# A change to a kernel

A Trainium2 kernel in raw Bass. Each change is traced through the code before it is run; then its result is given, and at the end why.

## The inputs

From the reference program:

~~~python
D_MODEL = 2048
BATCH = 1
SEQ = 256
DEPTH = 1
N_MEM = 256
D_MIX = D_MODEL
GROUP_W = D_MIX // 4
GLA_HEADS = 4
GLA_DV = GROUP_W // GLA_HEADS
GLA_DK = GLA_DV // 2
GLA_QK = GLA_HEADS * GLA_DK
GLA_V = GLA_HEADS * GLA_DV
GLA_RANK = 16
GLA_GATE_NORM = 16.0
GLA_CHUNK = 64
FNET_GROUPS = 4
FNET_CH = GROUP_W // FNET_GROUPS
HY_W = GROUP_W
HY_ORDER = 2
HY_BANDS = 16
HY_EMB = 2 * HY_BANDS + 1
HY_FFN = 64
HY_DECAY_SLOW = -math.log(1e-2) / 1.5
HY_DECAY_FAST = -math.log(1e-2) / 0.3
SC_W = GROUP_W
SHORT_W = 3
IN_SPLITS = (GLA_QK, GLA_QK, GLA_V, GLA_V, 2 * GLA_RANK, GROUP_W, 3 * HY_W, 3 * SC_W)
D_IN = 2 * GLA_QK + 2 * GLA_V + 2 * GLA_RANK + GROUP_W + 3 * HY_W + 3 * SC_W
XA_HEADS = 4
XA_HD = D_MODEL // XA_HEADS
D_FF = ((8 * D_MODEL // 3 + 255) // 256) * 256
EPS = 1e-6
DEPTH_2 = 2
CHUNK = 64
Q_BLOCK = 128
N_A = DEPTH_2 // 2
N_B = DEPTH_2 - N_A
CONV_E = D_MODEL
CONV_WIDTH = 31
DIFF_HEADS = 8
DIFF_HEAD_DIM = 128
DIFF_V = DIFF_HEADS * 2 * DIFF_HEAD_DIM
def setup_inputs(seed=0):
    out = dict(first_inputs(seed))
    for name, value in second_inputs(seed + 1).items():
        if name != "x":
            out[name + "_2"] = value
    return out
def setup_inputs(seed=0):
    import zlib
    import numpy as np
    out = dict(_drawn_inputs(seed))
    spreads = {}
    factors = {'gla_gk_b': 4.565,
     'gla_norm_g': 8.0,
     'hy_ffn_b1': 8.0,
     'hy_ffn_b2': 7.66,
     'hy_sin_freq': 8.0,
     'grp_norm_g': 3.203,
     'mem_norm_g': 8.0,
     'a_norm_g_2': 4.831,
     'a_dw_b_2': 2.892,
     'a_ln_g_2': 6.014,
     'a_ln_b_2': 6.394,
     'kv_norm_g_2': 5.857,
     'k_norm_g_2': 8.0,
     'b_norm_g_2': 6.071,
     'b_q_norm_g_2': 8.0,
     'b_subln_g_2': 8.0}
    for name, (base, spread) in spreads.items():
        noise = np.random.default_rng([zlib.crc32(name.encode()), seed]).standard_normal(out[name].shape)
        drawn = base * np.exp(spread * noise) if base else spread * noise
        out[name] = __import__('jax').numpy.asarray(drawn.astype(out[name].dtype))
    for name, factor in factors.items():
        out[name] = (out[name] * factor).astype(out[name].dtype)
    return out
~~~

## The kernel

This version passes the check below. Parts that the changes do not touch are left out, as marked.

~~~python
import math
import numpy as np
import concourse.bass as bass
from concourse import mybir
F32 = mybir.dt.float32
F32R = mybir.dt.float32r
U32 = mybir.dt.uint32
AF = mybir.ActivationFunctionType
AL = mybir.AluOpType
AX = mybir.AxisListType
P = 128
T = 256
# ... lines 13 to 23 left out
GAINS = [
    ("norm", "norm_g", 48, 0, 0), ("mem", "mem_norm_g", 16, 0, 48), ("anorm", "a_norm_g_2", 16, 0, 64),
    ("kvn", "kv_norm_g_2", 16, 0, 80), ("bn", "b_norm_g_2", 16, 0, 96), ("lng", "a_ln_g_2", 16, 0, 112),
    ("lnb", "a_ln_b_2", 16, 1, 0), ("dwb", "a_dw_b_2", 16, 1, 16), ("gla", "gla_norm_g", 1, 1, 32),
    ("grp", "grp_norm_g", 12, 1, 33), ("kn", "k_norm_g_2", 1, 1, 45), ("qn", "b_q_norm_g_2", 1, 1, 46),
# ... lines 29 to 39 left out
    def done(self, kind, *key, by=1):
        self.count[kind] = self.count.get(kind, 0) + by
        if self.counting:
            assert not key or (kind,) + key not in self.at, (kind, key)
            self.at[(kind,) + key] = self.count[kind]
        return self.sem(kind), by
    def landed(self, kind, *key):
        return self.done(kind, *key, by=16)
    def of(self, kind, *key):
        return self.sem(kind), 1 if self.counting else self.at[(kind,) + key]
# ... lines 50 to 58 left out
class Engine:
    def __init__(self, e):
        self.e, self.seen = e, {}
    def wait_ge(self, sem, value):
        if self.seen.get(sem.name, 0) < value:
            self.seen[sem.name] = value
            self.e.wait_ge(sem, value)
# ... lines 66 to 81 left out
    def reduce(self, o, i, op, **kw):
        return self.e.tensor_reduce(o, i, AX.X, op, **kw)
# ... lines 84 to 93 left out
class Ring:
    def __init__(self, signals, banks):
        self.signals, self.banks, self.held, self.at = signals, banks, [], {}
    def take(self, key, freed_by):
        n = len(self.held)
        self.held.append(freed_by)
        self.at[key] = n % len(self.banks)
        free = self.held[n - len(self.banks)] if n >= len(self.banks) else None
        return self.ap(key), self.signals.of(*free) if free else (self.signals.sem("w_used"), 0)
# ... lines 103 to 112 left out
def build_program(nc, I, C, out):
    S = Signals(nc)
    done, landed, of, now = S.done, S.landed, S.of, S.now
# ... lines 116 to 124 left out
    TMP = at("TMP", 116, [1024])
# ... lines 126 to 170 left out
    EX, PT = TMP[:, 0:512], TMP[:, 512:1024]
# ... lines 172 to 188 left out
    MROW = TMP[0:1, 768:1024]
    banks = [nc.alloc_psum_tensor(f"ps{i}", [P, 512], F32) for i in range(8)]
    pairs = [(banks[0], banks[1]), (banks[2], banks[3])]
    pa, pb = Ring(S, banks[4:6]), Ring(S, banks[6:8])
    columns = {"free": 8}
    def cols(name, n):
        if name not in columns:
            columns[name] = ST[:, columns["free"]:columns["free"] + n]
            columns["free"] += n
            assert columns["free"] <= 256
        return columns[name]
# ... lines 200 to 203 left out
    def mixgain(k):
        return gain("gla") if k < 4 else gain("grp", k - 4)
    def diff_exps(n):
        a = GC[:, 2:4, :] if n % 2 == 0 else TMP[:, 0:512].rearrange("p (m c) -> p m c", m=2)
        return a
    def diff_turned(n):
        return GC[:, 4, :] if n % 2 == 0 else TMP[:, 512:768]
# ... lines 211 to 216 left out
    lam = cols("lam", 4)
    sg = cols("sg", 2)
    chunks, number = [], {}
    def plan(name, by, W, c0, w=512, r0=0, kt=16, order=None):
        number[name] = len(chunks)
        W = I[W]
        W = W[0] if len(W.shape) == 3 else W
        chunks.append((by, W, c0, w, r0, kt, order or list(range(0, kt, 4 if w == 512 else 16))))
    for name, by, c0, w in (("g", "act", 1024, 512), ("scb", "act", 3616, 512), ("hy0", "act", 2080, 512),
                            ("hy1", "act", 2592, 512), ("hy2", "act", 3104, 512), ("scc", "act", 4128, 512),
                            ("sch", "dve", 4640, 512), ("qk", "act", 0, 512), ("lr", "dve", 1536, 32),
# ... lines 228 to 234 stand in the diff
        plan(("xq", i), "act", "w_xq", i * 512)
    for i in range(4):
        plan(("xo", i), "act", "w_xo", i * 512)
    for a, b in ((0, 6), (6, 11)):
        for i in range(a, b):
            plan(("gate", i), "act", "w_gate_up", i * 512)
            plan(("up", i), "dve", "w_gate_up", DFF + i * 512)
        for i in range(4):
            plan(("down", a, i), "dve" if a == 0 else "act", "w_down", i * 512, r0=a * 512, kt=(b - a) * 4)
    for i in range(4):
        plan(("cb", i), "act", "a_w_in_2", D + i * 512)
        plan(("ca", i), "dve", "a_w_in_2", i * 512)
    for i in range(4):
        plan(("cz", i), "act", "a_w_in_2", 2 * D + i * 512)
    for i in range(4):
        plan(("co", i), "act", "a_w_out_2", i * 512)
    for i in range(4):
        plan(("dk", i), "dve", "w_kv_2", i * 512)
    for i in range(4):
        plan(("dv", i), "act", "w_kv_2", (4 + i) * 512)
    for i in range(4):
        plan(("dq", i), "dve", "b_w_in_2", i * 512)
    for i in range(4):
# ... lines 258 to 264 stand in the diff
            for name in names:
                _, W, c0, w, r0, kt, order = chunks[number[name]]
                per, ks = (4, 2) if w == 512 else (16, 16)
                k = order[m]
                src = W[r0 + k * P:r0 + (k + per) * P, c0:c0 + w].rearrange("(k p) c -> p k c", p=P)
                for j in range(per // ks):
                    ends[name] = len(halves) + 1
                    line.append((name, m * (per // ks) + j, (m + 1) * per == kt and (j + 1) * ks == per))
                    halves.append((len(pieces), j * ks * w, ks, w))
                pieces.append((src, per, w))
    for name in number:
        if name in TOGETHER:
            plan_pieces((name, TOGETHER[name]))
        elif name not in TOGETHER.values():
# ... lines 279 to 298 left out
    def evicted(name):
        by = chunks[number[name]][0]
        return of("evict_" + by, number[name])
    def evict(name):
        by = chunks[number[name]][0]
        return done("evict_" + by, number[name])
    def mixslice(i):
        return MIX[:, :, i * 512:(i + 1) * 512]
    def nat(buf):
        return lambda t, k: buf[:, t, k * P:(k + 1) * P]
    def heads(ap, c=128):
# ... lines 310 to 315 stand in the diff
    def put_each(name, j, steps):
        for n, step in enumerate(steps):
            if step:
                put(name, j + n, step)
    def ahead(h):
        return min(h + min(3, h // 2), len(halves) - 1)
    put("g", -1, ("x1T", 0))
    put_each("g", 0, [("x1T", k) for k in range(2, 16, 2)])
    put("g", 7, ("sine", 1))
    put_each("scb", 0, [("x1sq", 0), ("sine", 2), ("x1sq", 1), ("g_out",)])
    put_each("scb", 2, [("decay", 0), None, ("window", 0, 0), ("window", 0, 1), ("decay", 1), ("window", 1, 0)])
    put_each("scb", 5, [("filter", 0, 0), ("filter", 0, 1)])
    put_each("scb", 6, [("hf", 0, 0), ("hf", 0, 1)])
    put_each("hy0", 0, [("window", 1, 1), ("ED", 0, 1), ("spectrum", 0), ("combine", 0)])
    put("hy0", 0, ("ED", 0, 0))
    put_each("hy0", 4, [("filter", 1, 0), ("filter", 1, 1)])
    put_each("hy0", 5, [("hf", 1, 0), ("hf", 1, 1), ("ED", 1, 1)])
    put("hy0", 6, ("ED", 1, 0))
    put_each("hy1", 0, [("spectrum", 1), ("combine", 1)])
    put("hy1", 3, ("tables",))
    for n, i in (("hy1", 0), ("hy2", 1), ("scc", 2), ("qk", 3)):
        put_each(n, 3, [("short", i, s) for s in range(3)])
    put("scc", 0, ("fold", 0, 0))
    put("scc", 2, ("fold", 0, 1))
    put_each("scc", 6, [("back", 0, 0), ("back", 0, 1)])
    put("sch", 2, ("fold", 1, 0))
    put("sch", 4, ("fold", 1, 1))
    put("sch", 7, ("back", 1, 0))
    put_each("qk", 0, [("back", 1, 1), ("norm", 2), ("rdiag",), ("rows",)])
# ... lines 345 to 370 stand in the diff
    for h in range(4):
        n = ("xq", h + 1) if h < 3 else ("xo", 0)
        put(n, 0, ("qxT", h))
        for s, j in (("att", 1), ("attT", 3 if h < 3 else 2), (("atto", 0), 5 if h < 3 else 3), (("atto", 1), 6 if h < 3 else 4)):
            put(n, j, (s, h) if isinstance(s, str) else (s[0], h, s[1]))
    for i in range(4):
        n = ("xo", i + 1) if i < 3 else ("gate", 0)
        put_each(n, 0, [("x3T", 4 * i), ("x3T", 4 * i + 2)])
    for i in range(11):
        put(("down", 0, 0) if i == 5 else ("down", 6, 0) if i == 10 else ("gate", i + 1), 0, ("ffT", i))
    for i in range(4):
        n = ("down", 6, i + 1) if i < 3 else ("cb", 0)
        put_each(n, 0, [("x4T", 4 * i), ("x4T", 4 * i + 2)])
    put_each(("cb", 0), 2, [("x4scale", 0), ("x4scale", 1), ("x4sq", 0), ("x4sq", 1), ("x4r",)])
    conv_slots = [(n, i) for i in range(4) for n in ("cb", "ca")] + [("cz", i) for i in range(4)]
    conv_slots = [(n, j) for n in conv_slots for j in range(8)]
    START, PACE = 18, 9.1
    def conv_put(slot, *steps):
        put(*conv_slots[int(slot)], *steps)
# ... lines 390 to 397 left out
        conv_put(pair_end(q), ("centre", q) if q > 1 else ("copy", q))
        if q < 6:
            conv_put(max(pair_end(q) + 1, 16 * ((q + 2) // 2) + 18), ("tap0", q + 2))
    conv_put(pair_end(1) + 1, ("provisional",))
    conv_put(pair_end(1) + 2, ("centre", 0), ("centre", 1))
    conv_put(pair_end(1) + 4, ("square", 0), ("square", 1), ("add", 1))
    for q in range(2, 7):
        conv_put(pair_end(q) + 1, ("square", q))
        conv_put(pair_end(q) + 2, ("add", q))
    for i in range(3):
        conv_put(8 * i + 73, ("zT", i))
# ... lines 409 to 415 stand in the diff
    out_put(94, ("normal", 1), ("gate_z", 0), ("y_hi", 0), ("y_lo", 0))
    out_put(95, ("silu_y", 1), ("gate_z", 1), ("y_hi", 1), ("y_lo", 1))
    out_put(97, ("zT", 3))
    for q in range(2, 8):
        out_put(92 + 2 * q, ("normal", q), ("silu_y", q))
        out_put(93 + 2 * q, ("gate_z", q), ("y_hi", q), ("y_lo", q))
    put_each(("co", 1), 6, [("x5T", 0), ("x5T", 2)])
    for i in range(1, 4):
        n = ("co", i + 1) if i < 3 else ("dk", 0)
        put_each(n, 0, [("x5T", 4 * i), ("x5T", 4 * i + 2)])
    put_each(("dk", 0), 2, [("x5bT", k) for k in range(0, 12, 2)])
    put_each(("dk", 1), 0, [("x5bT", 12), ("x5bT", 14)])
    for i in range(4):
        put(("dk", i + 1) if i < 3 else ("dv", 0), 3, ("dkT", i))
    diff_slots = [(("dq", i), j) for i in range(4) for j in range(8)] + [(("dz", i), j) for i in range(4) for j in range(8)]
    diff_slots += [(("do", 0), j) for j in range(8)]
    def diff_put(slot, *steps):
        put(*diff_slots[slot], *steps)
# ... lines 434 to 437 left out
        for lag, what in ((7, "dscale"), (6, "dsquare"), (5, "do"), (4, "dcopy"), (3, "dt"), (2, "dp"), (1, "dexp"), (0, "ds")):
# ... lines 439 to 445 left out
    def pe_program(engine):
        e = Engine(engine)
        def turn(key, freed_by, src):
            b, free = pa.take(key, freed_by)
# ... lines 450 to 454 left out
        def turn_nat(stage, k, buf):
            turn((stage, k), ("T_lo", stage, k), lambda t, j: buf[:, t, (k + j) * P:(k + j + 1) * P])
# ... lines 457 to 459 left out
        def filters(o, t):
            e.wait_ge(*of("sine", 2))
            e.wait_ge(*of("d_hw3", 0))
            for half in range(2):
                b, free = pa.take(("filter", o, t, half), ("filter", o, t, half))
# ... lines 465 to 468 left out
        def spectrum(o):
            e.wait_ge(*of("ED", o, 1))
            e.wait_ge(*of("d_fd", 2))
            for part, ring, kind in ((0, pa, "pa"), (1, pb, "pb")):
                for t in range(2):
                    b, free = ring.take(("spectrum", o, part, t), ("spectrum", o, part))
# ... lines 475 to 477 left out
        def fold(o, a):
            ring, kind = (pa, "pa") if a == 0 else (pb, "pb")
            e.wait_ge(*(of("short", 0, 2) if o == 0 else of("back", 0, 1)))
            for j in (a, 2 + a):
                b, free = ring.take(("fold", o, j), ("fold", o, a))
# ... lines 483 to 486 left out
        def back(o, t):
            b, free = pb.take(("back", o, t), ("back", o, t))
# ... lines 489 to 495 left out
        def gates(d):
            b, free = pa.take(("gates", d), ("gate_min", d))
# ... lines 498 to 502 left out
            i.then_inc(*done("pa", ("gates", d)))
        def scores(d):
            e.wait_ge(*of("decayed", d, "ks"))
            for par in range(2):
                b, free = pa.take(("scores", d, par), ("score", d, par))
# ... lines 508 to 515 left out
                i.then_inc(*done("pa", ("scores", d, par)))
        def states(d):
            order = (0, 1, 2) if d == 0 else (3, 2, 1)
            e.wait_ge(*of("kn", d))
            e.wait_ge(*evicted("v"))
            for par in range(2):
                b, free = pb.take(("states", d, par), ("state", d))
                e.wait_ge(*free)
                for h in range(4):
                    for n, c in enumerate(order):
# ... lines 526 to 530 left out
                i.then_inc(*done("pb", ("states", d, par)))
        def gla_out(s):
            b, free = pb.take(("glao", s), ("gla_scaled", s))
            e.wait_ge(*free)
            e.wait_ge(*of("state", 1))
            e.wait_ge(*of("score", 1, 1))
            groups = [[], []]
            for h in range(4):
                for c in (2 * s, 2 * s + 1):
                    half = slice((c % 2) * 64, (c % 2) * 64 + 64)
                    hp = slice((h % 2) * 64, (h % 2) * 64 + 64)
                    o = b[half, h * 128:(h + 1) * 128]
                    n = (h % 2) * T + ((h // 2) * 2 + c // 2) * 64
                    src = slice((h // 2) * T + c * 64, (h // 2) * T + c * 64 + 64)
                    v = VV[half, c // 2, h * 128:(h + 1) * 128]
                    groups[c % 2] += [(c % 2, o, SCORE[0][half, n:n + 64], v), (c % 2, o, SCORE[1][half, n:n + 64], v)]
                    if c > 0:
                        groups[h % 2].append((c % 2, o, QE[0][hp, src], STATE[0][hp, h // 2, c - 1, :]))
                    if c < 3:
                        groups[h % 2].append((c % 2, o, QE[1][hp, src], STATE[1][hp, h // 2, 2 - c, :]))
            begun = set()
            for c, o, l, r in groups[0]:
                i = e.matmul(o, l, r, c not in begun, False)
                begun.add(c)
            i.then_inc(*done("gla_group", s))
            e.wait_ge(*of("gla_group", s))
            for c, o, l, r in groups[1]:
                i = e.matmul(o, l, r, c not in begun, False)
# ... lines 559 to 568 stand in the diff
            for s in range(2):
                i = e.matmul(b[:, :], FU[:, s, g * 128:(g + 1) * 128], FC[:, s, :], s == 0, s == 1)
# ... lines 571 to 576 stand in the diff
                e.matmul(o, buf[:, s * P:(s + 1) * P], CC[:, 0, :], True, False)
                i = e.matmul(o, buf[:, T + s * P:T + (s + 1) * P], CC[:, 1, :], False, True)
            i.then_inc(*done("pb", ("fy", g)))
        def attend(h):
            b, free = pa.take(("att", h), ("att_exp", h))
            e.wait_ge(*free)
            e.wait_ge(*of("qxT", 4 * h + 2))
            e.wait_ge(*of("xkT", 14))
            for t in range(2):
                for j in range(4):
                    i = e.matmul(b[:, t * T:(t + 1) * T], QX[:, 4 * h + j, t * P:(t + 1) * P], XK[:, 4 * h + j, :], j == 0, j == 3)
            i.then_inc(*done("pa", ("att", h)))
        def attend_out(h, q):
            k = 4 * h + 2 * q
            b, free = pb.take(("atto", k), ("T_lo", "xo", k))
# ... lines 592 to 605 left out
        def stats_part():
            b, free = pa.take(("stats_part",), ("stats_part", 0))
# ... lines 608 to 610 left out
        def stats():
            b, free = pa.take(("stats",), ("variance", 2))
# ... lines 613 to 616 left out
        def stats_spread():
            b, free = pb.take(("statsT",), ("normalised", 7))
# ... lines 619 to 624 left out
            pb.take(("y",), ("T_lo", "y", 10))
        def diff_scores(n):
            h, t = n // 2, n % 2
            nk = P * (t + 1)
            b, free = pa.take(("ds", n), ("diff_exp", n))
# ... lines 630 to 639 left out
        def diff_turn(n):
            t = n % 2
            b, free = pa.take(("dt", n), ("diff_T", n))
# ... lines 643 to 647 left out
        def diff_out(n):
            h, t = n // 2, n % 2
            b, free = pb.take(("do", n), ("diff_o", n))
# ... lines 651 to 656 left out
        def step(what, *a):
            k = a[0] if a else None
            if what == "sine":
                b, free = pa.take(("sine", k), ("sine", k))
# ... lines 661 to 668 left out
            elif what == "spread":
                b, free = pa.take(("spread",), ("lambda", "all"))
# ... lines 671 to 673 left out
                e.matmul(b[:, 0:1], ONE[0:1, :], lam[0:1, 3:4], True, True).then_inc(*done("pa", ("spread",)))
# ... lines 675 to 686 left out
            elif what == "rows":
                b, free = pa.take(("rows",), ("rows", 0))
# ... lines 689 to 693 left out
            elif what == "gates":
                gates(k)
            elif what == "kn":
                e.wait_ge(*of("decayed", k, "kd"))
                turn(("kn", k), ("kn", k), lambda p_, s: KD[k][:, p_ * T + s * P:p_ * T + (s + 1) * P])
            elif what == "scores":
                scores(k)
            elif what == "states":
                states(k)
            elif what == "glao":
                gla_out(k)
            elif what == "fnet1":
                fnet1(k)
            elif what == "fnet2":
                fnet2(k)
            elif what == "mixT":
                e.wait_ge(*(of("gla_o", 1) if k < 4 else of("normed", k // 4)))
                turn_nat("mix", k, MIX)
# ... lines 712 to 722 left out
            elif what == "attT":
                e.wait_ge(*of("att_p", k))
                turn(("attT", k), ("att_T", k), lambda t, mt: EX[:, t * T + mt * P:t * T + (mt + 1) * P])
# ... lines 726 to 730 left out
            elif what == "ffT":
                e.wait_ge(*evicted(("up", k)))
                for q in (0, 2):
                    turn(("ff", 4 * k + q), ("T_lo", "ff", 4 * k + q), lambda t, j: AC[:, t, (q + j) * P:(q + j + 1) * P])
# ... lines 735 to 740 left out
            elif what == "tap0":
                pb.take(("taps", k), ("copied", k) if k < 2 else ("centred", k))
            elif what == "provisional":
                b, free = pa.take(("provisional",), ("provisional", 0))
# ... lines 745 to 773 left out
        def first_half(xhi, xlo, hi, lo, ps):
# ... lines 775 to 779 left out
            e.wait_ge(*of("T_lo", "x1", 0))
# ... lines 781 to 786 left out
        def operand(name):
            kind = name if isinstance(name, str) else name[0]
            if kind in ("xkv",):
                return (Bhi, Blo), "mem"
            if kind == "mo":
                return (Ahi, Alo), "mix"
# ... lines 793 to 802 left out
            if kind == "co":
# ... lines 804 to 814 left out
        for h, (name, part, _) in enumerate(line):
            c = number[name]
            _, _, _, w, r0, kt, order = chunks[c]
            (xhi, xlo), stage = operand(name)
            ps = psum(name)
            seq = [k + j for k in order for j in range(4 if w == 512 else 16)]
# ... lines 821 to 823 left out
            if part == 0:
                for s in behind.get((name, -1), ()):
                    step(*s)
            if h == 0:
                first_half(xhi, xlo, hi, lo, ps)
            else:
# ... lines 830 to 832 left out
                for j in range(ks):
                    kk = seq[k + j]
                    e.wait_ge(*of("T_lo", stage, (r0 // P if stage == "ff" else 0) + kk // 2 * 2))
# ... lines 836 to 841 left out
                    early = stage == "mix" and kk in (8, 9)
# ... lines 843 to 849 left out
            for s in behind.get((name, part), ()):
                step(*s)
    GAIN = {"x1": lambda k: gain("norm", k), "mix": mixgain, "mem": lambda k: gain("mem", k),
            "x2": lambda k: gain("norm", 16 + k), "x3": lambda k: gain("norm", 32 + k), "x4": lambda k: FA[:, k:k + 1],
            "x5": lambda k: gain("kvn", k), "x5b": lambda k: gain("bn", k), "o": lambda k: sg[:, k % 2:k % 2 + 1]}
    SPLIT = {"x1": (Ahi, Alo), "mix": (Ahi, Alo), "mem": (Bhi, Blo), "x2": (Ahi, Alo), "x3": (Ahi, Alo), "x4": (Ahi, Alo),
             "x5": (Ahi, Alo), "x5b": (Dhi, Dlo), "o": (Ohi, Olo), "xo": (Bhi, Blo), "ff": (Fhi, Flo)}
    LAID = {"x1": XT, "mem": MEMT}
    def split_slot(stage, k):
        if (stage, k) == ("mix", 8):
            return 0
        return k if stage != "ff" or k < 24 else k - 24
    def act_program(engine):
        e = Engine(engine)
        def t_hi(stage, k, ring, kind, key):
            b, n = flat(LAID[stage][:, k:k + 2, :]) if stage in LAID else ring.ap(key), split_slot(stage, k)
            hi = EHI if (stage, k) == ("mix", 8) else SPLIT[stage][0]
# ... lines 867 to 878 left out
        def evict_squares(name, stage, i):
            ps, ss, c = psum(name), cols(("add", stage), 8), slice(i * 512, (i + 1) * 512)
            e.wait_ge(*of("x_add", stage, i, 0))
            e.activation(ps[0], X[:, 0, c], AF.Square, accum_out=ss[:, i:i + 1])
            e.wait_ge(*of("x_add", stage, i, 1))
            e.activation(ps[1], X[:, 1, c], AF.Square, accum_out=ss[:, 4 + i:5 + i]).then_inc(*evict(name))
# ... lines 885 to 891 left out
        def evict_chunk(name):
            kind, i = (name, 0) if isinstance(name, str) else (name[0], name[-1])
            r1, r2, r3 = (cols(("r", s), 2) for s in ("x1", "x2", "x3"))
            rm, ra, rd = (cols(("r", s), 2) for s in ("mem", "x4b", "x5"))
# ... lines 896 to 903 left out
            elif kind == "qk":
                e.wait_ge(*of("normed", 3))
# ... lines 906 to 908 left out
            elif kind == "fnet":
                evict_copy(name, lambda h: FU[:, h, :], scale=r1)
            elif kind == "mo":
                evict_squares(name, "x2", i)
            elif kind == "xkv" and i < 4:
                e.wait_ge(*of("rstd", "mem"))
# ... lines 915 to 917 left out
            elif kind == "xkv":
                e.wait_ge(*of("T_lo", "mem", 14))
# ... lines 920 to 941 left out
            elif kind == "co":
                evict_squares(name, "x5", i)
            elif kind == "dk":
                evict_head_squares(name, i, of("pa", ("dkT", 4 * i - 2)) if i else full(("co", 3)))
# ... lines 946 to 952 left out
        def gate_logs(d):
            b = pa.ap(("gates", d))
            e.wait_ge(*of("pa", ("gates", d)))
# ... lines 956 to 988 left out
        def silu_y(q):
# ... lines 990 to 992 left out
            elif q:
                e.wait_ge(*of("T_lo", "y", 2 * (q - 1 if q < 3 else q - 3)))
# ... lines 995 to 1001 left out
        def step(what, *a):
# ... lines 1003 to 1006 left out
            elif what == "g_out":
                e.wait_ge(*of("T_lo", "x1", 14))
                e.wait_ge(*of("rstd", "x1"))
                evict_copy("g", lambda h: MIX[:, h, 0:512], AF.Silu, cols(("r", "x1"), 2))
            elif what == "x1sq":
# ... lines 1012 to 1014 left out
                e.activation(JUNK[:, :], X[:, k, :], AF.Square, accum_out=cols(("ss", "x1"), 2)[:, k:k + 1]) \
# ... lines 1016 to 1026 left out
            elif what == "window":
# ... lines 1028 to 1032 left out
                elif t:
                    e.wait_ge(*of("T_lo", "x1", 14))
                e.activation(WIN[t][:, :], DEC[:, :], AF.Exp, scale=ALT[:, t, 64:65]).then_inc(*done("window", k, t))
            elif what == "spectrum":
                if k:
                    e.wait_ge(*of("spectrum", 0, 1))
                for part, ring, kind in ((0, pa, "pa"), (1, pb, "pb")):
                    e.wait_ge(*of(kind, ("spectrum", k, part)))
                    e.activation(ODD[:, part, :], ring.ap(("spectrum", k, part, 1))[:, :]).then_inc(*done("odd", k, part))
            elif what == "norm":
                ss = cols(("ss", "group", k), 2)
                if k == 2:
                    e.wait_ge(*of("back", 1, 1))
                elif k == 3:
                    e.wait_ge(*of("short", 3, 3))
# ... lines 1048 to 1054 stand in the diff
            elif what == "qkT":
                e.wait_ge(*of("pa", ("qkT", k)))
                e.activation((QT, KT)[k][:, :, :], kc(pa.ap(("qkT", k))[:, :]), scale=0.125 if k == 0 else 1.0) \
                    .then_inc(*done("qkT", k))
            elif what == "rows":
                e.wait_ge(*of("pa", ("rows",)))
                e.activation(RROW[:, :], pa.ap(("rows",))[:, 0:T]).then_inc(*done("rows", 0))
            elif what == "gln":
# ... lines 1063 to 1070 stand in the diff
                e.wait_ge(*of("pb", ("fy", 3)))
                for s in range(2):
                    e.activation(MIX[:, s, 512:1024], pb.ap(("fy", s))[:, :]).then_inc(*done("fnet", s))
            elif what == "mixT":
                if k != 8:
                    e.wait_ge(*full("fnet"))
                e.wait_ge(*of("d_g1", 0))
                t_hi("mix", k, pa, "pa", ("mix", k))
            elif what == "memsq":
                e.wait_ge(*of("d_m", 1))
                for t in range(2):
                    e.activation(XM[:, t, :], MEM[:, t, :], AF.Square, accum_out=cols(("ss", "mem"), 2)[:, t:t + 1]) \
                        .then_inc(*done("mem_sq", t))
            elif what == "memT":
                t_hi("mem", k, pa, "pa", ("mem", k))
            elif what == "x2T":
                e.wait_ge(*full(("mo", 3)))
                t_hi("x2", k, pa, "pa", ("x2", k))
# ... lines 1089 to 1095 stand in the diff
                i.then_inc(*done("att_exp", k))
            elif what == "atto":
                n = 4 * k + 2 * a[1]
                e.wait_ge(*full(("xkv", 7)))
                t_hi("xo", n, pb, "pb", ("atto", n))
            elif what == "x3T":
                e.wait_ge(*full(("xq", 3)))
                t_hi("x3", k, pa, "pa", ("x3", k))
            elif what == "ffT":
                e.wait_ge(*full(("xo", 3) if k < 6 else ("down", 0, 3)))
                for q in (0, 2):
# ... lines 1107 to 1111 left out
            elif what == "x4sq":
                e.wait_ge(*of("x4_scaled", k))
                e.activation(XF[:, k, :], X[:, k, :], AF.Square, accum_out=cols(("ss", "x4b"), 2)[:, k:k + 1]) \
# ... lines 1115 to 1150 left out
            elif what == "x5bT":
                e.wait_ge(*full(("co", 3)))
# ... lines 1153 to 1180 left out
        for h, (name, part, last) in enumerate(line):
            if part == 0:
                for s in behind.get((name, -1), ()):
                    step(*s)
# ... lines 1185 to 1190 left out
            for s in behind.get((name, part), ()):
                step(*s)
            if last:
                evict_chunk(name)
    def dve_program(engine):
        e = Engine(engine)
        def t_lo(stage, k, ring, key):
            b, n = flat(LAID[stage][:, k:k + 2, :]) if stage in LAID else ring.ap(key), split_slot(stage, k)
            hi, lo = (EHI, ELO) if (stage, k) == ("mix", 8) else SPLIT[stage]
# ... lines 1200 to 1205 left out
            i.then_inc(*done("T_lo", stage, k))
        def add_x(name, stage, i):
# ... lines 1208 to 1211 left out
            if i == 3:
                e.wait_ge(*evicted(name))
                e.reduce(cols(("ss", stage), 2), kc(cols(("add", stage), 8), 4), AL.add).then_inc(*done("x_ss", stage))
        def head_norm(name):
            ps, rd = psum(name), cols(("r", "x5"), 2)
            ss, r = cols(("head_ss", name[1] % 2), 8), cols(("head_r", name[1] % 2), 8)
            for h in range(2):
                e.wait_ge(*of("head_sq", name, h))
                e.reduce(ss[:, 4 * h:4 * h + 4], heads(ND[:, h, :]), AL.add).then_inc(*done("head_sum", name, h))
            e.wait_ge(*of("rstd", name))
            for h in range(2):
                rb = r[:, 4 * h:4 * h + 4].unsqueeze(2).to_broadcast([P, 4, 128])
                i = e.stt(heads(ND[:, h, :]), heads(ps[h]), rd[:, h:h + 1], rb, AL.mult, AL.mult)
# ... lines 1225 to 1229 left out
        def evict_chunk(name):
# ... lines 1231 to 1242 left out
            elif kind == "lr":
                e.wait_ge(*of("normed", 3))
# ... lines 1245 to 1247 left out
            elif kind == "mo":
# ... lines 1249 to 1280 left out
            elif kind == "co":
# ... lines 1282 to 1320 left out
        def filter_sums(o, t):
# ... lines 1322 to 1326 left out
            if t == 0:
                e.wait_ge(*now("ED_step"))
                e.wait_ge(*of("d_sk", o))
                e.tensor_tensor(ED[0:1, 0, 0:512], ED[0:1, 0, 0:512], TMP[0:1, 0:512], AL.add)
# ... lines 1331 to 1360 left out
        def fold(o, a):
# ... lines 1362 to 1373 left out
            e.tensor_tensor(TMP[:, 0:512], bi[:, :], im, AL.mult)
            e.tensor_tensor(yi, br[:, :], im, AL.mult)
            e.tensor_tensor(TMP[:, 512:1024], bi[:, :], re, AL.mult).then_inc(*done("fold", o, a))
            e.wait_ge(*of("fold", o, a))
            e.tensor_tensor(yr, yr, TMP[:, 0:512], AL.subtract)
            e.tensor_tensor(yi, yi, TMP[:, 512:1024], AL.add).then_inc(*done("product", o, a))
# ... lines 1380 to 1383 left out
        def gate_minima(d):
            b = pa.ap(("gates", d))
# ... lines 1386 to 1407 left out
        def decay_args(d):
            ref, end = (32, 63) if d == 0 else (31, 0)
            B = ch(BB[:, :])
            def spread(j):
                return B[:, :, j:j + 1].to_broadcast([P, 8, 64])
            e.wait_ge(*of("cumsum", d))
            e.tensor_tensor(ch(QS[d][:, :]), B, spread(ref), AL.subtract).then_inc(*done("decay_arg", d, "qs"))
            e.tensor_tensor(ch(KD[d][:, :]), spread(end), B, AL.subtract).then_inc(*done("decay_arg", d, "kd"))
# ... lines 1416 to 1420 left out
        def scores(d):
# ... lines 1422 to 1424 left out
            for par in range(2):
                e.wait_ge(*of("pa", ("scores", d, par)))
                e.copy_predicated(ch(SCORE[d][:, par * T:(par + 1) * T]), mask, ch(pa.ap(("scores", d, par))[:, 0:T])) \
                    .then_inc(*done("score", d, par))
        def states(d):
            order = (0, 1, 2) if d == 0 else (3, 2, 1)
            for par in range(2):
                e.wait_ge(*of("pb", ("states", d, par)))
            e.wait_ge(*of("decay_exp", d, "dk"))
            for p_ in range(2):
                for i, c in enumerate(order):
                    u = pb.ap(("states", d, c % 2))[:, p_ * T + (i // 2) * P:p_ * T + (i // 2 + 1) * P]
                    kind = ("state", d) if p_ and i == 2 else ("state_step",)
                    if i == 0:
                        e.tensor_copy(STATE[d][:, p_, 0, :], u).then_inc(*done(*kind))
                    else:
# ... lines 1441 to 1450 stand in the diff
            e.wait_ge(*of("gla_scaled", s))
            e.wait_ge(*evicted("g"))
            e.tensor_tensor(MIX[:, s, 0:512], MIX[:, s, 0:512], sq, AL.mult).then_inc(*done("gla_o", s))
        def taps(q, piece):
            b = pb.ap(("taps", q))
            e.wait_ge(*of("tap0", q))
            for j in range(max(4 * piece, 1), min(4 * piece + 4, CW)):
                for k in (2 * q, 2 * q + 1):
                    o = b[:, k % 2 * T:(k % 2 + 1) * T]
                    if j > 1:
# ... lines 1461 to 1470 left out
        def stats():
            b, dm, sq, var, part = pa.ap(("stats",)), cols("dm", 2), cols("dm_sq", 2), cols("var", 2), cols("part", 4)
# ... lines 1473 to 1477 left out
            e.tensor_tensor(sq, dm, dm, AL.mult).then_inc(*done("mean_sq", 0))
            e.wait_ge(*of("mean_sq", 0))
            e.wait_ge(*of("variance", 1))
            e.tensor_tensor(var, var, sq, AL.subtract).then_inc(*done("variance", 2))
# ... lines 1482 to 1498 left out
        def y_lo(q):
            s = slice(2 * q, 2 * q + 2)
            e.wait_ge(*of("T_hi", "y", 2 * q))
            e.tensor_tensor(Clo[:, s, :], kc(y_bank(q)[:, :]), f(Chi[:, s, :]), AL.subtract).then_inc(*done("T_lo", "y", 2 * q))
# ... lines 1503 to 1513 left out
        def step(what, *a):
# ... lines 1515 to 1519 left out
            elif what == "lambda":
# ... lines 1521 to 1523 left out
                e.reduce(lam[0:1, 0:2], LP[0:1, 0:4:2, :], AL.add).then_inc(*done("lambda", "sums"))
# ... lines 1525 to 1528 left out
            elif what == "spread":
                e.wait_ge(*of("pa", ("spread",)))
                e.tensor_scalar(LAM[:, 0:1], pa.ap(("spread",))[:, 0:1], -1.0, AL.mult).then_inc(*done("lambda", "all"))
# ... lines 1532 to 1543 left out
            elif what == "normed":
# ... lines 1545 to 1547 left out
                e.tensor_scalar(o[:, 1, :], o[:, 1, :], r[:, 1:2], AL.mult).then_inc(*done("normed", k))
            elif what == "rdiag":
                r = cols(("r", "x1"), 2)
                e.wait_ge(*of("pb", ("back", 1, 1)))
                e.wait_ge(*of("rstd", "x1"))
                e.wait_ge(*of("d_id", 0))
                e.tensor_scalar(RDIAG[:, 0, :], IDN[:, :], r[:, 0:1], AL.mult)
                e.tensor_scalar(RDIAG[:, 1, :], IDN[:, :], r[:, 1:2], AL.mult).then_inc(*done("rows_diag", 0))
            elif what == "gmin":
                gate_minima(k)
            elif what == "gcum":
                gate_sums(k)
            elif what == "dargs":
# ... lines 1561 to 1576 stand in the diff
            elif what == "mixT":
                e.wait_ge(*of("d_g1", 0))
                t_lo("mix", k, pa, ("mix", k))
            elif what == "memT":
                t_lo("mem", k, pa, ("mem", k))
            elif what == "x2T":
                t_lo("x2", k, pa, ("x2", k))
            elif what in ("xkT", "qxT"):
                e.wait_ge(*of("mem_sq", 1))
                for q in (4 * k, 4 * k + 2):
                    e.wait_ge(*of("pa", (what, q)))
                    e.tensor_copy((XK if what == "xkT" else QX)[:, q:q + 2, :], kc(pa.ap((what, q))[:, :])).then_inc(*done(what, q))
            elif what == "att":
                b, mx, sm = pa.ap(("att", k)), cols(("att_max", k), 2), cols(("att_sum", k), 2)
                e.wait_ge(*of("pa", ("att", k)))
                e.reduce(mx, kc(b[:, :]), AL.max).then_inc(*done("att_step"))
# ... lines 1593 to 1599 left out
            elif what == "attT":
                if k:
                    e.wait_ge(*of("pb", ("atto", 4 * k - 2)))
                e.wait_ge(*of("pa", ("attT", k)))
                e.tensor_copy(PT, pa.ap(("attT", k))[:, :]).then_inc(*done("att_T", k))
# ... lines 1605 to 1640 left out
            elif what in ("dkT", "dqT"):
                dst, g, scale = (DKT, "kn", 1.0) if what == "dkT" else (DQT, "qn", 128 ** -0.5)
                e.wait_ge(*full(("co", 3) if what == "dkT" else ("dv", 3)))
# ... lines 1644 to 1647 left out
            elif what == "dexp":
                nk = P * (k % 2 + 1)
                e.wait_ge(*of("pa", ("ds", k)))
                e.reduce(cols(("dmax", k % 4), 2), pa.ap(("ds", k))[:, 0:2 * nk].rearrange("p (m c) -> p m c", m=2), AL.max, negate=True) \
# ... lines 1652 to 1669 left out
        for h, (name, part, last) in enumerate(line):
            if part == 0:
                for s in behind.get((name, -1), ()):
                    step(*s)
# ... lines 1674 to 1678 left out
            for s in behind.get((name, part), ()):
                step(*s)
            if last:
                evict_chunk(name)
    def pool_program(engine):
        e = Engine(engine)
        def rstd(name, ss, n, width, r):
            e.wait_ge(*of("half", 0))
            e.tensor_scalar(r, ss, 1.0 / width, AL.mult, EPS, AL.add).then_inc(*done("mean_square"))
# ... lines 1688 to 1700 left out
        def add_rstd(stage):
            e.wait_ge(*of("x_ss", stage))
            rstd(stage, cols(("ss", stage), 2), 2, D, cols(("r", stage), 2))
        def evict_chunk(name):
# ... lines 1705 to 1712 left out
            elif kind == "qk":
                e.wait_ge(*of("normed", 3))
# ... lines 1715 to 1719 left out
            elif kind == "mo" and i == 3:
# ... lines 1721 to 1727 left out
            elif kind == "co" and i == 3:
                add_rstd("x5")
            elif kind in ("dk", "dq"):
                if name == ("dk", 0):
                    e.wait_ge(*full(("co", 3)))
# ... lines 1733 to 1746 left out
        def step(what, *a):
            k = a[0] if a else None
            if what == "x1sq" and k == 1:
                e.wait_ge(*of("x1_sq", 1))
                rstd("x1", cols(("ss", "x1"), 2), 2, D, cols(("r", "x1"), 2))
            elif what == "window" and a == (0, 1):
                e.wait_ge(*of("window", 0, 1))
                e.dma_start(DEC[:, :], I["hy_decay"].flatten()[1024:2048].partition_broadcast(P)).then_inc(*landed("d_dec", 1))
            elif what == "ED" and a == (0, 0):
                e.wait_ge(*of("ED", 0, 0))
                e.dma_start(TMP[0:1, 0:512], I["hy_skip"][0, 1:2, :]).then_inc(*landed("d_sk", 1))
            elif what == "gmin":
                e.wait_ge(*evicted("lr"))
                e.memset(SCORE[k][:, :], 0.0).then_inc(*done("score_zero", k))
            elif what == "tables":
                e.wait_ge(*of("spectrum", 1, 1))
                for n, (o, c) in enumerate(((IDF, "idf"), (FC, "fc"), (CC, "cc"))):
                    e.dma_start(o[:, :, :], C[c]).then_inc(*landed("d_t", n))
# ... lines 1765 to 1775 stand in the diff
                for q in range(4):
                    e.dma_start(MEMT[:, 4 * q:4 * q + 4, :], C["memT"][:, 4 * q:4 * q + 4, :]).then_inc(*landed(f"d_memT{q}", 0))
            elif what == "memsq":
                e.wait_ge(*of("mem_sq", 1))
                rstd("mem", cols(("ss", "mem"), 2), 2, D, cols(("r", "mem"), 2))
            elif what == "x4sq" and k == 1:
                e.wait_ge(*of("x4_sq", 1))
                rstd("x4b", cols(("ss", "x4b"), 2), 2, D, cols(("r", "x4b"), 2))
            elif what == "centre" and k < 2:
                centre(k)
            elif what == "add":
# ... lines 1787 to 1814 left out
        e.dma_start(TMP[0:1, 0:512], I["hy_skip"][0, 0:1, :]).then_inc(*landed("d_sk", 0))
# ... lines 1816 to 1822 left out
        for h, (name, part, last) in enumerate(line):
            if part == 0:
                for s in behind.get((name, -1), ()):
                    step(*s)
# ... lines 1827 to 1831 left out
            for s in behind.get((name, part), ()):
                step(*s)
# ... lines 1834 to 1911 left out
_INS = ["x", "mem", "norm_g", "w_in", "gla_gk_w", "gla_gk_b", "gla_norm_g", "hy_conv_w", "hy_ffn_w1", "hy_ffn_b1",
        "hy_ffn_w2", "hy_ffn_b2", "hy_ffn_w3", "hy_sin_freq", "hy_decay", "hy_skip", "sc_conv_w", "grp_norm_g",
        "w_out", "mem_norm_g", "w_xq", "w_xkv", "w_xo", "w_gate_up", "w_down", "final_norm_g", "a_norm_g_2",
# ... lines 1915 to 1917 left out
def laid_out(inputs):
# ... lines 1919 to 1927 left out
    out = {"xT": turned(inputs["x"]), "memT": turned(inputs["mem"]), "gains": gains.transpose(2, 0, 1)}
# ... lines 1929 to 1949 left out
~~~

## The check

Each version is built for the chip and then run in the instruction-level simulator with its race detector on. The run must end, and the outputs must be finite and agree with the reference within bounds. A version can fail by a data race, a semaphore race, a deadlock, NaN or inf, wrong values, a read of memory that it has not written, or a refusal by the build. The simulator fills memory that was never written with NaN and refuses most reads of bytes that still belong to an earlier tile.

## Change 1, to the kernel above

~~~diff
--- before.py
+++ after.py
@@ -228,7 +228,7 @@
                             ("v", "act", 512, 512), ("fnet", "act", 1568, 512)):
         plan(name, by, "w_in", c0, w)
     for i in range(4):
-        plan(("mo", i), "act", "w_out", i * 512, order=[8, 12, 0, 4])
+        plan(("mo", i), "act", "w_out", i * 512, order=[8, 12, 4, 0])
     for i in range(8):
         plan(("xkv", i), "act", "w_xkv", i * 512)
     for i in range(4):
@@ -258,7 +258,7 @@
         plan(("dz", i), "act", "b_w_in_2", (4 + i) * 512)
     for i in range(4):
         plan(("do", i), "dve", "b_w_out_2", i * 512)
-    TOGETHER = {("co", 0): ("co", 1)}
+    TOGETHER = {("mo", 0): ("mo", 1), ("co", 0): ("co", 1)}
     pieces, halves, line, ends = [], [], [], {}
     def plan_pieces(names):
         for m in range(len(chunks[number[names[0]]][6])):
@@ -310,6 +310,8 @@
         return ap.rearrange("p (h c) -> p h c", c=c)
     def ch(ap):
         return ap.rearrange("p (n c) -> p n c", c=64)
+    def in_turn(a, b):
+        return [(n, j) for j0 in range(0, 8, 2) for n in (a, b) for j in (j0, j0 + 1)]
     behind = {}
     def put(name, j, *steps):
         behind.setdefault((name, j), []).extend(steps)
@@ -345,26 +347,27 @@
     put("qk", 2, ("normed", 2))
     put_each("qk", 6, [("norm", 3), ("normed", 3)])
     put("lr", 0, ("qkT", 0), ("qkT", 1))
-    gla_slots = [("v", j) for j in range(8)] + [("fnet", j) for j in range(8)]
-    for n, step in ((0, ("gates", 0)), (2, ("gmin", 0)), (1, ("gln", 0)), (3, ("gcum", 0)), (4, ("dargs", 0)), (4, ("gates", 1)),
-                    (5, ("dexpo", 0)), (7, ("gmin", 1)), (6, ("dmul", 0, 0)), (6, ("gln", 1)), (7, ("dmul", 0, 1)),
-                    (8, ("scores", 0)), (8, ("gcum", 1)), (9, ("dargs", 1)), (9, ("kn", 0)), (10, ("dexpo", 1)),
-                    (10, ("states", 0)), (11, ("dmul", 1, 0)), (12, ("dmul", 1, 1)), (13, ("scores", 1)), (13, ("kn", 1)),
-                    (13, ("mixT", 8)), (14, ("states", 1)), (15, ("glao", 0))):
-        put(*gla_slots[n], step)
+    gla_slots = [("v", j) for j in range(8)] + [("fnet", j) for j in range(8)] + in_turn(("mo", 0), ("mo", 1))
+    for n, *steps in ((0, ("gates", 0)), (1, ("gln", 0)), (2, ("gmin", 0)), (3, ("gcum", 0)), (4, ("dargs", 0), ("gates", 1)),
+                      (5, ("dexpo", 0)), (6, ("dmul", 0, 0), ("gln", 1)), (7, ("dmul", 0, 1), ("gmin", 1)),
+                      (8, ("scores", 0), ("gcum", 1)), (9, ("masked", 0), ("dargs", 1), ("kn", 0)),
+                      (10, ("keys", 0), ("dexpo", 1)), (11, ("dmul", 1, 0), ("states", 0)),
+                      (12, ("decayed_states", 0), ("dmul", 1, 1), ("scores", 1)), (13, ("masked", 1), ("kn", 1), ("mixT", 8)),
+                      (14, ("keys", 1)), (15, ("states", 1)),
+                      (16, ("decayed_states", 1), ("fnet1", 0), ("fnet1", 1)),
+                      (17, ("fnet_copy", 0), ("fnet_copy", 1), ("fnet2", 0), ("fnet2", 1), ("mixT", 12)),
+                      (18, ("fnet1", 2), ("fnet1", 3), ("mixT", 14)),
+                      (19, ("fnet_copy", 2), ("fnet_copy", 3), ("fnet2", 2), ("fnet2", 3)),
+                      (20, ("fnet3",), ("norm", 1), ("glao", 0)), (21, ("glao", 1), ("gla_sq", 0)),
+                      (22, ("normed", 1), ("gla_sq", 1), ("gla_sum", 0), ("mixT", 4)), (23, ("gla_sum", 1), ("mixT", 6)),
+                      (24, ("gla_scale", 0)), (25, ("gla_scale", 1)), (26, ("mixT", 0)), (27, ("mixT", 2)), (28, ("mem",))):
+        put(*gla_slots[n], *steps)
     put(("mo", 0), -1, ("mixT", 10))
-    put(("mo", 0), 0, ("mixT", 12), ("glao", 1), ("fnet1", 0), ("fnet1", 1))
-    put(("mo", 0), 1, ("fnet2", 0), ("mixT", 14), ("fnet1", 2), ("fnet2", 1), ("fnet1", 3))
-    put(("mo", 0), 2, ("mixT", 0), ("fnet2", 2), ("fnet2", 3), ("fnet3",))
-    put(("mo", 0), 3, ("mixT", 2), ("norm", 1))
-    put(("mo", 0), 4, ("normed", 1), ("mixT", 4))
-    put(("mo", 0), 5, ("mixT", 6))
-    put(("mo", 0), 6, ("mem",))
-    put(("mo", 1), 1, ("memsq",))
-    put(("mo", 1), 5, ("lambda",))
-    put(("mo", 2), 4, ("spread",))
-    put_each(("mo", 1), 2, [("memT", k) for k in range(0, 12, 2)])
-    put_each(("mo", 2), 0, [("memT", 12), ("memT", 14)])
+    put(("mo", 2), 1, ("memsq",))
+    put_each(("mo", 2), 2, [("memT", k) for k in range(0, 12, 2)])
+    put_each(("mo", 3), 0, [("memT", 12), ("memT", 14)])
+    put(("mo", 3), 2, ("lambda",))
+    put(("mo", 3), 6, ("spread",))
     put_each(("xkv", 0), 0, [("x2T", k) for k in range(0, 16, 2)])
     for i in range(4):
         put(("xkv", i + 1), 0, ("xkT", i))
@@ -409,7 +412,7 @@
     conv_put(88, ("stats_part",))
     conv_put(91, ("square", 7), ("stats",))
     conv_put(92, ("statsT",))
-    out_slots = conv_slots + [(("co", i), j) for j0 in range(0, 8, 2) for i in range(2) for j in (j0, j0 + 1)]
+    out_slots = conv_slots + in_turn(("co", 0), ("co", 1))
     def out_put(slot, *steps):
         put(*out_slots[slot], *steps)
     out_put(93, ("normal", 0), ("silu_y", 0))
@@ -559,10 +562,6 @@
                 begun.add(c)
             i.then_inc(*done("pb", ("glao", s)))
         def fnet1(g):
-            if g == 0:
-                for s in range(2):
-                    fb, free = pb.take(("fy", s), ("fnet", s))
-                    e.wait_ge(*free)
             b, free = pa.take(("fnet1", g), ("fnet1", g))
             e.wait_ge(*free)
             e.wait_ge(*evicted("fnet"))
@@ -571,6 +570,10 @@
             i.then_inc(*done("pa", ("fnet1", g)))
         def fnet2(g):
             buf = MIX[:, g % 2, 512:1024]
+            if g == 0:
+                for s in range(2):
+                    fb, free = pb.take(("fy", s), ("fnet", s))
+                    e.wait_ge(*free)
             e.wait_ge(*of("fnet1", g))
             for s in range(2):
                 o = pb.ap(("fy", s))[:, g * 128:(g + 1) * 128]
@@ -1048,7 +1051,7 @@
                     e.wait_ge(*of("group_sq", 2))
                 else:
                     e.wait_ge(*of("fnet", 1))
-                    e.wait_ge(*of("gla_sq", 1))
+                    e.wait_ge(*of("group_sq", 3))
                 for h in range(2):
                     i = e.activation(TMP[:, h * 512:(h + 1) * 512], mixslice(k)[:, h, :], AF.Square, accum_out=ss[:, h:h + 1])
                 i.then_inc(*done("group_sq", k))
@@ -1063,8 +1066,8 @@
                 gate_logs(k)
             elif what == "dexpo":
                 decay_exps(k)
-            elif what == "glao":
-                e.wait_ge(*of("group_sq", 3))
+            elif what == "gla_sq":
+                e.wait_ge(*of("group_sq", 1))
                 e.wait_ge(*of("pb", ("glao", k)))
                 e.activation(TMP[:, k * 512:(k + 1) * 512], pb.ap(("glao", k))[:, :], AF.Square).then_inc(*done("gla_sq", k))
             elif what == "fnet3":
@@ -1089,7 +1092,7 @@
             elif what == "att":
                 b, mx, sm = pa.ap(("att", k)), cols(("att_max", k), 2), cols(("att_sum", k), 2)
                 e.wait_ge(*of("att_max", k))
-                e.wait_ge(*(of("pa", ("attT", k - 1)) if k else of("group_sq", 1)))
+                e.wait_ge(*(of("pa", ("attT", k - 1)) if k else of("gla_o", 1)))
                 for t in range(2):
                     s = slice(t * T, (t + 1) * T)
                     i = e.activation(EX[:, s], b[:, s], AF.Exp, scale=XSC, bias=mx[:, t:t + 1], accum_out=sm[:, t:t + 1])
@@ -1441,10 +1444,11 @@
                         e.wait_ge(*now("state_step"))
                         e.stt(STATE[d][:, p_, i, :], STATE[d][:, p_, i - 1, :], DK[:, d, p_, c:c + 1], u, AL.mult, AL.add) \
                             .then_inc(*done(*kind))
-        def gla_out(s):
+        def gla_sum(s):
+            e.wait_ge(*of("gla_sq", s))
+            e.reduce(cols(("ss", "gla", s), 4), heads(TMP[:, s * 512:(s + 1) * 512]), AL.add).then_inc(*done("gla_sum", s))
+        def gla_scale(s):
             sq, b = TMP[:, s * 512:(s + 1) * 512], pb.ap(("glao", s))
-            e.wait_ge(*of("gla_sq", s))
-            e.reduce(cols(("ss", "gla", s), 4), heads(sq), AL.add).then_inc(*done("gla_sum", s))
             e.wait_ge(*of("rstd", ("gla", s)))
             rb = cols(("r", ("gla", s)), 4).unsqueeze(2).to_broadcast([P, 4, 128])
             e.tensor_tensor(heads(sq), heads(b[:, :]), rb, AL.mult).then_inc(*done("gla_scaled", s))
@@ -1561,16 +1565,18 @@
                 decay_args(k)
             elif what == "dmul":
                 decayed(*a)
-            elif what == "kn":
+            elif what == "keys":
                 e.wait_ge(*of("pa", ("kn", k)))
                 e.tensor_copy(KN[k][:, :], pa.ap(("kn", k))[:, :]).then_inc(*done("kn", k))
-            elif what == "scores":
+            elif what == "masked":
                 scores(k)
-            elif what == "states":
+            elif what == "decayed_states":
                 states(k)
-            elif what == "glao":
-                gla_out(k)
-            elif what == "fnet1":
+            elif what == "gla_sum":
+                gla_sum(k)
+            elif what == "gla_scale":
+                gla_scale(k)
+            elif what == "fnet_copy":
                 e.wait_ge(*(of("normed", 3) if k < 2 else of("pb", ("fy", k - 2))))
                 e.wait_ge(*of("pa", ("fnet1", k)))
                 e.tensor_copy(MIX[:, k % 2, 512:1024], pa.ap(("fnet1", k))[:, :]).then_inc(*done("fnet1", k))
@@ -1765,11 +1771,12 @@
             elif what == "norm":
                 e.wait_ge(*of("group_sq", k))
                 rstd(("group", k), cols(("ss", "group", k), 2), 2, 512, cols(("r", ("group", k)), 2))
-            elif what == "glao":
+            elif what == "gla_sum":
                 e.wait_ge(*of("gla_sum", k))
                 rstd(("gla", k), cols(("ss", "gla", k), 4), 4, 128, cols(("r", ("gla", k)), 4))
             elif what == "mem":
                 e.wait_ge(*of("T_lo", "mix", 6))
+                e.wait_ge(*of("T_lo", "mix", 2))
                 for t in range(2):
                     e.dma_start(MEM[:, t, :], I["mem"][0, t * P:(t + 1) * P, :]).then_inc(*landed("d_m", t))
                 e.dma_start(LP[0:1, :, :], I["b_lambda_2"]).then_inc(*landed("d_lp", 0))
~~~

### Trace

1. Hunks in diff order.
 - `mo` order becomes `[8, 12, 4, 0]`.
 - `TOGETHER` pairs `("mo",0)` with `("mo",1)`, and `in_turn` lists their half order.
 - The GLA/FNet schedule is rewritten over 32 slots. DVE steps get their own names (`masked`, `keys`, `decayed_states`, `fnet_copy`, `gla_sum`, `gla_scale`), and ACT gets `gla_sq`. The mem, lambda and spread steps move later.
 - The `fy` takes on ring `pb` (banks 6, 7) move from `fnet1` to `fnet2`.
 - ACT `norm` 1 waits on `group_sq` 3, `gla_sq` waits on `group_sq` 1, and `att` waits on `gla_o` 1 (all about TMP).
 - DVE `gla_out` is split in two. Pool's `glao` becomes `gla_sum`, and Pool's `mem` also waits on `T_lo mix 2`.

2. Does `in_turn` match the real line order? For paired names the loops run m, then name, then j in 0..1. That gives (mo0,0),(mo0,1),(mo1,0),(mo1,1),(mo0,2)... `in_turn` gives the same for j0=0, 2, 4, 6. Slots are therefore 16=(mo0,0), 17=(mo0,1), 18=(mo1,0), 19=(mo1,1), 20=(mo0,2), 24=(mo0,4), 28=(mo0,6). They agree.

3. Are the operands of `mo` split before PE consumes them in the new order?
 - Part 2 of mo0 (slot 20) needs kk 12; `mixT` 12 is in slot 17.
 - Part 3 (slot 21) needs 14; `mixT` 14 is in slot 18.
 - Part 4 (slot 24) needs 4, which comes in slot 22, and part 5 (slot 25) needs 6, from slot 23.
 - Part 6 (slot 28) needs 0, from slot 26, and part 7 (slot 29) needs 2, from slot 27.
 Each PE wait follows PE's own transpose, so no self-block comes from this order.

4. Ring `pb`: states 0 (slot 11), states 1 (slot 15), `fy` 0 and 1 (slot 17), glao 0 and 1 (slots 20, 21). The `fy` takes are freed by `("state",1)`, made by DVE `decayed_states` 1 in slot 16. Glao 0 and 1 are freed by `("fnet",0)` and `("fnet",1)`, made by ACT `fnet3` in slot 20. That step needs only `pb` fy 3, issued in slot 19. ACT's `gla_sq` 0 comes in slot 21, after it. This ring has no cycle.

5. Ring `pa` has two banks (4, 5), and `take` returns `self.held[n - 2]` as the release. Up to slot 13:
 - scores 0 takes two banks (slot 8).
 - kn 0 (slot 9) is freed by score (0,0), which DVE `masked` 0 makes as its first step in slot 9.
 - scores 1 (slot 12) are freed by score (0,1) and by `kn` 0 (DVE `keys` 0, slot 10).
 - kn 1 and mixT 8 (slot 13) are freed by score (1,0) and (1,1). DVE `masked` 1 stands before DVE's `mixT` 8 in that slot.
 - mixT 10, at (mo0,-1), is freed by `kn` 1, which `keys` 1 makes in slot 14.
 All of these can proceed.

6. From slot 16 on, number the takes from i:
 - i: fnet1 0, freed by T_lo mix 8.
 - i+1: fnet1 1, freed by T_lo mix 10.
 - i+2: mixT 12 (slot 17), freed by `("fnet1",0)`.
 - i+3: fnet1 2 (slot 18), freed by `("fnet1",1)`.
 - i+4: fnet1 3, freed by T_lo mix 12.
 - i+5: mixT 14 (slot 18), freed by held[i+3] = `("fnet1",2)`.
 The first five are supplied: DVE does `fnet_copy` 0, `fnet_copy` 1 and then `mixT` 12, all in slot 17.

7. Who increments `("fnet1",2)`? Only DVE: `e.tensor_copy(MIX[:, k % 2, 512:1024], ...).then_inc(*done("fnet1", k))`, now under `what == "fnet_copy"`. The table puts it in slot 19: `(19, ("fnet_copy", 2), ("fnet_copy", 3), ...)`. PE's own `fnet1` increments `done("pa", ...)`, a different semaphore. So PE stands at mixT 14 in slot 18 until DVE reaches its slot 19.

8. Can DVE reach slot 19? PE, ACT, DVE and Pool each walk `line` and run `behind[(name, part)]` in list order. DVE handles `mixT` itself: `t_lo("mix", k, pa, ("mix", k))`. In slot 18 it meets `("mixT",14)` before anything of slot 19. That step subtracts the high half from the transposed bank, so it needs PE's transpose and ACT's `T_hi`; the sibling `y_lo` prints that form, `e.wait_ge(*of("T_hi", "y", 2 * q))`. ACT's `t_hi` for mix 14 in turn reads the bank that PE has not filled. The wait lines inside `t_lo`, `t_hi` and the tail of `turn` are left out. The passing kernel's dataflow through those banks needs them, and `turn` visibly fetches `free`.

9. Could the queues pass one another? The PSUM page of the Trainium skill states that VectorE's queue is strict FIFO, and a blocked wait in the DVE program holds what follows. TensorE completes matmuls in order and only pulls weight loads ahead. Neither lets `fnet_copy` 2 overtake `mixT` 14. The cycle is: PE mixT 14 → DVE `fnet_copy` 2 → (program order) DVE `mixT` 14 → PE mixT 14.

10. Was this absent before? The old slot (mo0,1) had `("mixT",14), ("fnet1",2)`, and DVE's copy was the same-named step `fnet1`. Every release therefore stood in DVE's list in the order of PE's takes. Splitting off the copies and placing mixT 14 after both fnet1 2 and 3 takes a third bank before any copy.

11. Remaining places. TMP: norm 1 (ACT, slot 20), then `gla_sq` behind `group_sq` 1, then the DVE reduce. The scale is behind `rstd`, which Pool makes after `gla_sum`. `att` behind `gla_o` 1 covers the last reader of TMP. Pool's `mem` is behind `T_lo mix 2`, now the last mix transpose. States 1 now stands after the last `fnet` half, so the FU eviction no longer follows it. FU's address is left out, so nothing is concluded there.

12. Weighing: the ring cycle in slot 18 does not depend on timing, since it follows from program orders and two banks. It should stop PE, DVE and ACT before any `mo` output exists. A possible alias race would need unseen addresses. The forecast is a hang at the take for mixT 14.

Verdict before the run: it deadlocks (chance of passing: 3 in 100).

### Result

The version deadlocked.

~~~text
DeadlockException: Deadlock detected!
simulate(): machine quiescent with 51 timeline(s) still parked — deadlock:
  core 0 I-1453: parked on SemWait { wait: SyncWait { sync_type: semaphore, id: 186, ant_name: Some("group_sq"), wait_mode: sem_ge_imm, wait_value: Some(3), wait_reg: None }, receive_overhead_ns: 35 }
  core 0 I-2206: parked on SemWait { wait: SyncWait { sync_type: semaphore, id: 107, ant_name: Some("pa"), wait_mode: sem_ge_imm, wait_value: Some(35), wait_reg: None }, receive_overhead_ns: 8 }
  core 0 I-304: parked on SemWait { wait: SyncWait { sync_type: semaphore, id: 104, ant_name: Some("lo_dve"), wait_mode: sem_ge_imm, wait_value: Some(88), wait_reg: None }, receive_overhead_ns: 0 }
  core 0 I-5187: parked on SemWait { wait: SyncWait { sync_type: semaphore, id: 102, ant_name: Some("T_hi"), wait_mode: sem_ge_imm, wait_value: Some(12), wait_reg: None }, receive_overhead_ns: 7 }
[cut]
~~~

## Trying a fix

Steps 6 to 8 already found this fault. The wait `T_hi` >= 12 counts eight x1 splits, then mix 8, 10, 12 and 14, so it is DVE's wait for mix 14; `pa` 35 is likely ACT's for that transpose. `group_sq` 3 is `norm` 1 behind them. The list is cut.

~~~diff
--- before.py
+++ after.py
@@ -357,5 +357,5 @@
                       (16, ("decayed_states", 1), ("fnet1", 0), ("fnet1", 1)),
                       (17, ("fnet_copy", 0), ("fnet_copy", 1), ("fnet2", 0), ("fnet2", 1), ("mixT", 12)),
-                      (18, ("fnet1", 2), ("fnet1", 3), ("mixT", 14)),
+                      (18, ("mixT", 14), ("fnet1", 2), ("fnet1", 3)),
                       (19, ("fnet_copy", 2), ("fnet_copy", 3), ("fnet2", 2), ("fnet2", 3)),
                       (20, ("fnet3",), ("norm", 1), ("glao", 0)), (21, ("glao", 1), ("gla_sq", 0)),
~~~

Now `mixT` 14 is freed by `fnet1` 1, copied in slot 17; `fnet1` 2 by `T_lo` mix 12 and `fnet1` 3 by `T_lo` mix 14. DVE reaches each release before its next blocked step, and `mixT` 4 and 6 follow `fnet_copy` 2 and 3. The main risk is a race: `states` 1 now stands after the last `fnet` half, so FU's eviction could overwrite KN if they share bytes. Their addresses are left out. A pass is more likely than not. Chance of passing: 70 in 100.

The patched version passed the check.

The pass confirms that the order inside slot 18 was the fault. The patch cures it and keeps the rest of the change, though the patched version was not run on a chip. With it, `fnet1` 2 waits for `T_lo` of mix 12 instead of `fnet1` 1, and `fnet1` 3 waits for `T_lo` of mix 14 instead of mix 12. Placing `mixT` 14 last in slot 19 should also serve, untried. The forecast's worry about FU and KN guessed at left-out addresses; the check found no race there.

## Why change 1 failed

The rule comes from the code: `take` hands out a bank on the release two takes back, and that release has to precede, in its own engine's list, every step that waits, directly or through another engine, on the new take. Before the change `("mixT", 14)` stood ahead of `("fnet1", 2)`, and the shared step name put each copy at its take's place. A chip would hang too, since these are real semaphore waits in in-order programs (not run).

The trace in hindsight. The forecast before the first run was right, and by the right cause. Steps 6 to 8 decided it. Step 8 relied on left-out waits inside `turn`, `t_hi` and `t_lo`; the parked `T_hi` wait bears out the one in `t_lo`. PE's own wait on `fnet1` for mix 14 is not among the printed lines of the cut list; it is inferred from `take` and borne out by the patch. Step 11 left open whether moving `("states", 1)` endangers FU. The patched version keeps that move and passes, so the check finds no fault there. The same holds for the `pb`, TMP and `mem` changes of steps 4 and 11.

To carry over. When a change reorders steps that take from a two-bank ring, list the takes in PE order and check that the release two takes back stands, in the list of the engine that makes it, before any step there that waits, directly or through another engine, on the new take.
